# A change to a kernel

A Trainium2 kernel in raw Bass. Each change is traced through the code before it is run; then its result is given, and at the end why.

## The inputs

From the reference program:

~~~python
D_MODEL = 1024
BATCH = 1
SEQ = 512
DEPTH = 1
CTX_LEN = 256
GRID_W = 64
RET_HEADS = 8
RET_DK = 64
RET_DV = 64
QK_WIDTH = RET_HEADS * RET_DK
RET_WIDTH = RET_HEADS * RET_DV
RET_CHUNK = 128
ROPE_PAIRS_PER_AXIS = RET_DK // 4
ROPE_BASE = 10000.0
FNET_GROUPS = 4
FNET_GROUP_DIM = 128
FNET_WIDTH = FNET_GROUPS * FNET_GROUP_DIM
MIX_WIDTH = RET_WIDTH + FNET_WIDTH
Q_OFF = 0
K_OFF = Q_OFF + QK_WIDTH
V_OFF = K_OFF + QK_WIDTH
G_OFF = V_OFF + RET_WIDTH
F_OFF = G_OFF + RET_WIDTH
IN_WIDTH = F_OFF + FNET_WIDTH
PEER_HEADS = 8
PEER_D_KEY = 256
PEER_N_KEYS = 128
PEER_N_EXPERTS = PEER_N_KEYS * PEER_N_KEYS
PEER_TOPK = 16
PEER_BLOCK = 128
N_MOD = 6
EPS = 1e-6
kernel_name = 'hybrid_retention_fnet_peer_dit_layer'
_drawn_inputs = setup_inputs
def setup_inputs(seed: int = 0) -> dict:
    key = jax.random.key(seed)
    ks = jax.random.split(key, 24)
    f32 = jnp.float32
    def nrm(k, shape, scale):
        return jax.random.normal(k, shape, f32) * scale
    def gain(k, shape):
        return 1.0 + 0.05 * jax.random.normal(k, shape, f32)
    base_decay = -(5.0 + jnp.arange(RET_HEADS, dtype=f32)) * np.float32(np.log(2.0))
    return {
        'x': nrm(ks[0], (BATCH, SEQ, D_MODEL), 1.0),
        'c': nrm(ks[1], (BATCH, D_MODEL), 1.0),
        'ctx': nrm(ks[2], (BATCH, CTX_LEN, D_MODEL), 1.0),
        'c_ctx': nrm(ks[3], (D_MODEL,), 1.0),
        'w_ada': nrm(ks[4], (DEPTH, D_MODEL, N_MOD * D_MODEL), 0.5 * D_MODEL ** -0.5),
        'b_ada': nrm(ks[5], (DEPTH, N_MOD * D_MODEL), 0.01),
        'norm_pre_mix': gain(ks[6], (DEPTH, D_MODEL)),
        'norm_post_mix': gain(ks[7], (DEPTH, D_MODEL)),
        'w_in': nrm(ks[8], (DEPTH, D_MODEL, IN_WIDTH), D_MODEL ** -0.5),
        'ret_decay_fwd': base_decay[None, :] + nrm(ks[9], (DEPTH, RET_HEADS), 0.05),
        'ret_decay_bwd': base_decay[None, :] + nrm(ks[10], (DEPTH, RET_HEADS), 0.05),
        'ret_norm_gain': gain(ks[11], (DEPTH, RET_WIDTH)),
        'w_out': nrm(ks[12], (DEPTH, MIX_WIDTH, D_MODEL), MIX_WIDTH ** -0.5),
        'norm_pre_ffn': gain(ks[13], (DEPTH, D_MODEL)),
        'norm_post_ffn': gain(ks[14], (DEPTH, D_MODEL)),
        'peer_w_query': nrm(ks[15], (DEPTH, D_MODEL, PEER_HEADS * PEER_D_KEY), D_MODEL ** -0.5),
        'peer_sub_keys_1': nrm(ks[16], (DEPTH, PEER_N_KEYS, PEER_D_KEY // 2), (PEER_D_KEY // 2) ** -0.5),
        'peer_sub_keys_2': nrm(ks[17], (DEPTH, PEER_N_KEYS, PEER_D_KEY // 2), (PEER_D_KEY // 2) ** -0.5),
        'peer_u': nrm(ks[18], (DEPTH, PEER_N_EXPERTS, D_MODEL), D_MODEL ** -0.5),
        'peer_v': nrm(ks[19], (DEPTH, PEER_N_EXPERTS, D_MODEL), D_MODEL ** -0.5),
    }
def setup_inputs(seed=0):
    import zlib
    import numpy as np
    out = dict(_drawn_inputs(seed))
    spreads = {}
    factors = {'norm_post_ffn': 3.984}
    for name, (base, spread) in spreads.items():
        noise = np.random.default_rng([zlib.crc32(name.encode()), seed]).standard_normal(out[name].shape)
        drawn = base * np.exp(spread * noise) if base else spread * noise
        out[name] = jnp.asarray(drawn.astype(out[name].dtype))
    for name, factor in factors.items():
        out[name] = (out[name] * factor).astype(out[name].dtype)
    return out
~~~

## The kernel

This version passes the check below. Parts that the changes do not touch are left out, as marked.

~~~python
from contextlib import ExitStack
import math
import numpy as np
import concourse.bass as bass
from concourse import mybir
F32 = mybir.dt.float32
F32R = mybir.dt.float32r
U32 = mybir.dt.uint32
F16 = mybir.dt.float16
ALU = mybir.AluOpType
ACT = mybir.ActivationFunctionType
AX = mybir.AxisListType.X
P = 128
D = 1024
KC = D // P
N = 512
TB = N // P
# ... lines 18 to 21 left out
DH = 64
PAIRS = HEADS // 2
W512 = 512
GROUPS = 4
EPS = 1e-6
PH = 8
TOPK = 16
CAND = 64
PICKS = PH * TOPK
KEYS = 128
EB = 128
NEG = -3.0e38
RAW = 4
SPLIT = 4
PART_RING = 4
OUT_UNITS = ((0, 2), (0, 3), (1, 2), (1, 3), (0, 0), (0, 1), (1, 0), (1, 1))
Q_BANKS = (0, 1)
ND = 384
TD = ND // P
TOP_ORDER = (3, 0, 1, 2)
FIN_ORDER = (3, 0, 1, 2)
TOK_STEP = 8
STEPS = ND // TOK_STEP
PART_A = 54
EXP_AT = PART_A - 3
REST_DVE = PART_A + 2
PART_END = PART_A + STEPS // 7 * 8 + STEPS % 7
CHUNK = 64
CHUNK_STEPS = CHUNK // TOK_STEP
CHUNKS = ND // CHUNK
GRP = 8
GROUPS_V = EB // GRP
BUFS = 2
U_RING = 4
V_RING = 4
G_RING = 6
G_EARLY = 9
W_SCALE = 2.0 ** 14
# ... lines 60 to 67 left out
FIRST_W_AT = (EB - 9, EB - 7, EB - 4)
# ... lines 69 to 72 left out
def act_rows(b):
# ... lines 74 to 77 left out
    if b >= EB:
        return 1 if b < EB + V_ACT else 0
    late = PICKS - V_ACT - FIRST_ROWS - STEPS - 3 * (PART_END - PART_A - STEPS)
    return share(late, b - STORED_AT, EB - STORED_AT)
def mix_rows(b):
    return share(PICKS, b - MIX_V, EB - 4 - MIX_V) if MIX_V <= b < EB - 4 else 0
# ... lines 84 to 89 left out
def gathers_at():
    third = sum(SEARCH_ROWS[2])
    used = [19 + 5 * k // 4 for k in range(third)] + [34 + k for k in range(sum(SEARCH_ROWS[3]))]
    used += [PART_A - 2] * EARLY_ROWS + [b for b in range(PART_A, EB + V_ACT) for _ in range(act_rows(b))]
    first = []
    for k in range(PICKS):
        due = max(14 + k, used[k] - 5)
        behind = row_behind(k)
        first.append(due if behind is None else max(due, used[behind] + 2))
    return [[k for k in range(PICKS) if first[k] == b] for b in range(REST_DVE)]
C_C, C_BADA, C_NPM, C_NPF, C_POST, C_RET, C_DECP, C_DECH, C_END = 0, 16, 64, 72, 80, 96, 100, 108, 124
ROPE_KINDS = 6
def plan_units():
# ... lines 103 to 105 left out
    units += [("out", half * W512, j) for half, j in OUT_UNITS]
    units += [("q", c * P, 0) for c in range(2 * PH)]
    return units
def build(nc, x, ctxt, cols, w_ada, w_in, w_out, w_q, keys, u_t, u_nat, v_nat, rope, dft, dft_small, ident_in,
# ... lines 110 to 113 left out
    with es:
        def sem(name):
            return es.enter_context(nc.semaphore(name))
# ... lines 117 to 132 left out
        def small(name, shape, dt=F32):
            size = 4 * int(np.prod(shape))
            t = at(name, small_at[0], shape, dt)
            small_at[0] += -(-size // 64) * 64
            assert small_at[0] <= 229344
            return t
# ... lines 139 to 147 left out
        xs = at("xs", rC, [TB, D])
        dft_raw = at("dft_raw", rC, [2 * TB, N])
        x2 = at("x2", rC, [TB, D])
        ada_w = [at(f"ada_w{k}", rE + 8 * K * k if k < 4 else rF + 8 * K * (k - 4), [2 * D]) for k in range(KC)]
        mod_rows = at("mod_rows", rI, [2 * D])
        part_w = [at(f"part_w{i}", (rJ + 8 * K, rJ + 12 * K, rI + 8 * K, rI + 12 * K)[i], [D]) for i in range(PART_RING)]
        part_acc = [at(f"part_acc{g}", (rH if g < 2 else rF) + 4 * K * (g % 2), [D]) for g in range(4)]
        diag = at("diag", rG + 8 * K, [2, D])
# ... lines 156 to 158 left out
        gg_both = at("gg_both", rB + 8 * K, [2, D])
        gg_last = at("gg_last", rH + 4 * K, [D])
        raw = at("raw", rD, [RAW, D])
        blk_raw = [at(f"blk_raw{i}", (rD, rD + 4 * K, rC, rC + 4 * K)[i], [D]) for i in range(U_RING)]
        g_buf = at("g_buf", rD + 8 * K, [2, ND])
        row_at = (rH, rJ, rJ + 12 * K, rD + 12 * K, rC + 8 * K, rC + 12 * K, rJ + 8 * K, rE + 22 * K, rE + 26 * K)
        rows = [at(f"rows{i}", row_at[i], [D]) for i in range(G_EARLY)]
        ws_hi = [at(f"ws_hi{i}", rE + 8 * K * i, [D], F32R) for i in range(SPLIT)]
        ws_lo = [at(f"ws_lo{i}", rE + 8 * K * i + 4 * K, [D], F32R) for i in range(SPLIT)]
# ... lines 168 to 170 left out
        picks = at("picks", rE + 16 * K, [3, TB, PICKS])
# ... lines 172 to 174 left out
        cx = at("cx", rJ + 8 * K, [CB, D])
# ... lines 176 to 181 left out
        coef_hi = at("coef_hi", rE + 19 * K, [V_RING, ND], F32R)
        coef_lo = at("coef_lo", rE + 25 * K, [V_RING, ND], F32R)
        vs_hi = [at(f"vs_hi{i}", (rJ + 4 * K, rE, rE + 8 * K, rA + 16 * K)[i], [D], F32R) for i in range(V_RING)]
        vs_lo = [at(f"vs_lo{i}", (rJ + 4 * K, rE, rE + 8 * K, rA + 16 * K)[i] + 4 * K, [D], F32R) for i in range(V_RING)]
# ... lines 186 to 201 left out
        xn2 = at("xn2", rG, [TB, D])
        out_tmp = at("out_tmp", rF, [TB, D])
# ... lines 204 to 208 left out
        cpf = at("cpf", rB + 5 * K, [2, PICKS])
        cp_at = at("cp_at", rB + 6 * K, [5, PICKS], U32)
        w_stage = at("w_stage", rF, [2, EB, CHUNK])
        grp_g = at("grp_g", rF, [BUFS, GRP, ND])
        grp_w = at("grp_w", rF + 24 * K, [BUFS, CHUNKS, GRP, CHUNK])
        x2_back = at("x2_back", rI, [TB, D])
        fin = at("fin", rA, [TB, D])
        fin_sq = at("fin_sq", rD, [D])
        colp = small("colp", [C_END])
        ident = small("ident", [P])
        rope_sb = small("rope_sb", [TB, ROPE_KINDS, 32])
        csil = small("csil", [KC, 2])
        ones = small("ones", [P])
        mod2 = small("mod2", [4, KC])
        mod2_a = small("mod2_a", [KC])
        keys_sb = small("keys_sb", [2, KEYS])
        dfs_raw = small("dfs_raw", [2, P])
        dfs_hi = small("dfs_hi", [2, P], F32R)
        dfs_lo = small("dfs_lo", [2, P], F32R)
# ... lines 228 to 234 stand in the diff
        lgt = small("lgt", [6, 24])
        ck_pos = small("ck_pos", [2, CB])
        ck_dec = small("ck_dec", [2, CB, HEADS])
        delta = small("delta", [P])
        r_fwd = small("r_fwd", [P])
        r_bwd = small("r_bwd", [P])
        pos_rows = small("pos_rows", [2, P])
        chunk_dec = small("chunk_dec", [2, PAIRS])
        iota_b = small("iota_b", [P], F16)
# ... lines 244 to 247 left out
        cp = small("cp", [PICKS], U32)
        sm = small("sm", [TB * PH])
        ids = small("ids", [PICKS], U32)
        sp_w = small("sp_w", [PICKS])
        sp_act = small("sp_act", [PICKS])
        sp_coef = small("sp_coef", [PICKS])
        guard = small("guard", [1])
        junk = at("junk", rJ + 4 * K, [D])
        full2 = at("full2", rI, [2, N])
        junk2 = at("junk2", rB, [2, D])
        ps = es.enter_context(nc.psum_tensor("ps", [P, 8, 512], F32))
# ... lines 259 to 292 left out
        y_whole, ysq_done, yms_done, yrt_done, yrs_done, y_scaled = (
            sem("y_whole"), sem("ysq_done"), sem("yms_done"), sem("yrt_done"), sem("yrs_done"), sem("y_scaled"))
# ... lines 295 to 302 left out
        x2_out, x2_in, h2_done, ids_done = (
            sem("x2_out"), sem("x2_in"), sem("h2_done"), sem("ids_done"))
        rows_in = [sem(f"rows_in{i}") for i in range(G_EARLY)]
        rows_used, sp_w_done, sp_gelu, sp_coef_done = (
            sem("rows_used"), sem("sp_w_done"), sem("sp_gelu"), sem("sp_coef_done"))
        g_out = [sem("g_out0"), sem("g_out1")]
        cur_done, oh_done, w_mm, w_evac = sem("cur_done"), sem("oh_done"), sem("w_mm"), sem("w_evac")
        w_stored = [sem("w_stored0"), sem("w_stored1")]
        v_hi, v_lo, coef_done, coef_r, coef_l, v_mm = (
# ... lines 312 to 318 stand in the diff
            src = dram_k[kind].rearrange("(c p) n -> p c n", p=P)
            if kind == "q":
                return src[:, :, c0:c0 + P]
            return src[:, 2 * j:2 * j + 2, c0:c0 + W512]
        def unit_dst(n):
            t = raw[:, n % RAW, :]
            return t.rearrange("p (c n) -> p c n", c=KC if units[n][0] == "q" else 2)
        def slot(n):
            return n % 2 if 16 <= n < 20 else n % SPLIT
# ... lines 328 to 346 left out
        def _(sp):
            def load_unit(n):
                if n >= RAW:
                    sp.wait_ge(split_lo, n - RAW + 1)
                sp.dma_start(unit_dst(n), unit_src(n)).then_inc(raw_in[n % RAW], 16)
            def load_part(u):
                if u == 0:
                    sp.wait_ge(tr_done, 2 * KC)
                if u >= PART_RING:
                    sp.wait_ge(part_done, u - PART_RING + 1)
                g, kc = divmod(u, KC)
                sp.dma_start(part_w[u % PART_RING][:], w_ada[kc * P:(kc + 1) * P, (2 + g) * D:(3 + g) * D],
                             ).then_inc(part_in[u % PART_RING], 16)
            sp.dma_start(xs[:], x.rearrange("(b p) d -> p b d", p=P)).then_inc(x_in, 16)
            sp.dma_start(cx[:], ctxt.rearrange("(b p) d -> p b d", p=P)).then_inc(cx_in, 16)
            for kc in range(KC):
                sp.dma_start(ada_w[kc][:], w_ada[kc * P:(kc + 1) * P, 0:2 * D]).then_inc(ada_in[kc], 16)
            for n in range(n_units):
                if n == 8:
                    sp.dma_start(dft_raw[:], dft).then_inc(dft_in, 16)
                if n == 20 + RAW:
                    sp.wait_ge(dft_l, 4)
                    sp.dma_start(x2[:], x.rearrange("(b p) d -> p b d", p=P)).then_inc(x_again, 16)
# ... lines 370 to 373 left out
            sp.wait_ge(xn_done, 10)
            sp.dma_start(x2_dram.rearrange("(b p) d -> p b d", p=P), x2[:]).then_inc(x2_out, 16)
            def load_u(b):
                if b >= U_RING:
                    sp.wait_ge(u_lo, b - U_RING + 1)
                sp.dma_start(blk_raw[b % U_RING][:], u_t[b:b + 1, :, :].rearrange("a p n -> p (a n)"),
                             ).then_inc(blk_in[b % U_RING], 16)
            def store_w(chunk, piece):
                e = EB // CHUNK_STEPS
                dst = w_dram[chunk:chunk + 1, :, :].rearrange("a p n -> p (a n)")
                sp.dma_start(dst[:, piece * (e * CHUNK):(piece + 1) * (e * CHUNK)],
                             w_stage[:, chunk % 2, piece * e:(piece + 1) * e, :].rearrange("p b t -> p (b t)"),
                             ).then_inc(w_stored[chunk % 2], 16)
            def load_v(b):
                if b >= U_RING:
                    sp.wait_ge(v_lo, b - U_RING + 1)
                else:
                    sp.wait_ge(u_lo, EB - U_RING + b + 1)
                sp.dma_start(blk_raw[b % U_RING][:], v_nat[b * P:(b + 1) * P, :]).then_inc(blk_in[b % U_RING], 16)
            sp.wait_ge(split_lo, n_units - 3)
            load_u(0)
            sp.wait_ge(split_lo, n_units - 2)
            load_u(1)
            sp.wait_ge(x2_out, 16)
# ... lines 398 to 400 left out
            for b in range(EB):
                if b + U_RING < EB:
                    load_u(b + U_RING)
                else:
                    load_v(b + U_RING - EB)
                q = spreads_after(b)
                for _ in range(b >= PART_END or q is not None and q >= CHUNK_STEPS):
                    if stored < CHUNKS * CHUNK_STEPS:
                        if stored % CHUNK_STEPS == 0:
                            sp.wait_ge(w_evac, 2 * CHUNK_STEPS * (stored // CHUNK_STEPS + 1))
                        store_w(stored // CHUNK_STEPS, stored % CHUNK_STEPS)
                        stored += 1
            assert stored == CHUNKS * CHUNK_STEPS
            for half in range(2):
                sp.wait_ge(w_stored[half], 16 * CHUNK_STEPS * (CHUNKS // 2))
            for b in range(U_RING, EB):
                if b == 3 * U_RING:
# ... lines 418 to 426 stand in the diff
                      allow_small_or_imprecise_dtypes=True).then_inc(iotas, 1)
            pool.iota(iota_k[:], [[1, TOPK]], base=0, channel_multiplier=0,
                      allow_small_or_imprecise_dtypes=True).then_inc(iotas, 1)
            pool.iota(ck_pos[:, 0, :], [[-P, CB]], base=NCTX - 1, channel_multiplier=-1,
                      allow_small_or_imprecise_dtypes=True).then_inc(iotas, 1)
            pool.iota(ck_pos[:, 1, :], [[P, CB]], base=0, channel_multiplier=1,
                      allow_small_or_imprecise_dtypes=True).then_inc(iotas, 1)
            pool.iota(delta[:], [[1, P]], base=0, channel_multiplier=-1,
                      allow_small_or_imprecise_dtypes=True).then_inc(iotas, 1)
# ... lines 436 to 457 left out
            def gather(k):
                if row_behind(k) is not None:
                    pool.wait_ge(rows_used, row_behind(k) + 1)
                pool.indirect_dma_start(rows[row_slot(k)][:], None, u_nat if k < PICKS else v_nat,
                                        bass.IndirectOffsetOnAxis(ids[:, k % PICKS:k % PICKS + 1], 0),
                                        ).then_inc(rows_in[row_slot(k)], 16)
            begun = False
            placed = gathers_at()
            for b, due in enumerate(placed):
                rest(b)
                for k in due:
                    if not begun:
                        pool.wait_ge(ids_done, 1)
                        pool.wait_ge(x2_out, 16)
                        begun = True
# ... lines 473 to 483 stand in the diff
            act.dma_start(ident[:], ident_in).then_inc(ident_ld, 16)
            act.dma_start(rope_sb[:], rope).then_inc(rope_in, 16)
            act.dma_start(dfs_raw[:], dft_small).then_inc(tail_in, 16)
            act.dma_start(keys_sb[:], keys).then_inc(tail_in, 16)
            act.wait_ge(cols_in, 16)
            act.activation(csil[:].rearrange("p c t -> p (c t)"), colp[:, C_C:C_BADA], ACT.Silu).then_inc(silu_done, 1)
            act.activation(lgt[:, 0, :], colp[:, C_DECP:C_END], ACT.Exp).then_inc(lg_act, 1)
            act.wait_ge(lg_step, 1)
            act.activation(lgt[:, 2, :], lgt[:, 1, :], ACT.Ln).then_inc(lg_act, 1)
            def squares(srcs, to, first):
                for m, (src, bank) in enumerate(srcs):
                    if first + m:
                        act.wait_ge(sq_done, first + m)
                    act.activation(junk[:] if to is None else to, src, ACT.Square,
                                   accum_out=ss[:, bank:bank + 1]).then_inc(sq_done, 1)
# ... lines 499 to 503 left out
            act.activation(rs[:, 0:6], ss[:, 0:6], ACT.Sqrt).then_inc(rt_done, 1)
            act.wait_ge(ckd_done, 4)
            act.activation(ck_dec[:], ck_dec[:], ACT.Exp).then_inc(ret_act, 1)
            act.activation(chunk_dec[:].rearrange("p d c -> p (d c)"), lg[:, 0:2 * PAIRS], ACT.Exp,
                           scale=float(P)).then_inc(ret_act, 1)
# ... lines 509 to 517 left out
            act.activation(mod_rows[0:2, 0:D], ps[0:2, 0:2, :].rearrange("p a n -> p (a n)"),
# ... lines 519 to 531 left out
            def take_piece(p):
# ... lines 533 to 538 left out
                for cb in range(CB if p < 2 else 0):
                    src = ps[:, c_banks[p][cb], :]
                    act.activation([ck_sb, cv_sb][p][:, cb, :], src, ACT.Copy,
                                   scale=[DH ** -0.5, 1.0][p]).then_inc(proj_taken, 1)
# ... lines 543 to 589 left out
            def square(c2):
# ... lines 591 to 593 left out
                act.activation(ret_sq[:, c2 % 2, :], ps[:, 2 * c2 + 1, :], ACT.Square).then_inc(rsq_done, 1)
            act.wait_ge(dft1_done, 8)
            act.wait_ge(iotas, 7)
            for c2 in range(PAIRS):
                for d in range(2):
                    act.activation(dec_rows[:, c2, d, :], pos_rows[:, d, :], ACT.Exp,
                                   scale=lg[:, d * PAIRS + c2:d * PAIRS + c2 + 1]).then_inc(dec_done, 1)
            def root_ret(c2):
                act.wait_ge(rms_done, c2 + 1)
                act.activation(ret_rs[:, c2, :], ret_rs[:, c2, :], ACT.Sqrt).then_inc(rrt_done, 1)
# ... lines 604 to 630 left out
            act.activation(gg_last[:], gg_both[:, 1, :], ACT.Copy).then_inc(gg_step, 1)
            def square_y(tb):
                act.wait_ge(y_whole, tb + 1)
                if tb:
                    act.wait_ge(ysq_done, tb)
                act.activation(junk2[:, 0, :], y_banks[:, tb, :], ACT.Square,
                               accum_out=ss[:, tb:tb + 1]).then_inc(ysq_done, 1)
            def root_y(tb):
                act.wait_ge(yms_done, tb + 1)
                act.activation(rs[:, tb:tb + 1], ss[:, tb:tb + 1], ACT.Sqrt).then_inc(yrt_done, 1)
            def square_x(tb):
# ... lines 642 to 644 left out
                act.activation(junk2[:, 1, :], x2[:, tb, :], ACT.Square, accum_out=ss[:, 4 + tb:5 + tb]).then_inc(xsq_done, 1)
            def root_x(tb):
                act.wait_ge(xms_done, tb + 1)
                act.activation(rs[:, 4 + tb:5 + tb], ss[:, 4 + tb:5 + tb], ACT.Sqrt).then_inc(xrt_done, 1)
# ... lines 649 to 680 left out
            def load_first_g(piece):
                k = slice(piece * GRP // 2, (piece + 1) * GRP // 2)
                act.dma_start(grp_g[:, 0, k, :].rearrange("p k n -> p (k n)"),
                              g_dram[:, k.start * ND:k.stop * ND]).then_inc(grp_in[0], 16)
            def load_first_w(piece):
                a = slice(2 * piece, 2 * piece + 2)
# ... lines 687 to 695 left out
            def take_w(q):
# ... lines 697 to 700 left out
                for r in range(2):
                    t0 = TOK_STEP * k + 4 * r
                    src = ps[:, 2 + r, :].rearrange("p (t b) -> p b t", t=4)
                    act.activation(w_stage[:, chunk % 2, :, t0:t0 + 4], src, ACT.Copy,
                                   scale=1.0 / W_SCALE).then_inc(w_evac, 1)
            def round_v(b):
                act.wait_ge(blk_in[b % U_RING], 16 * ((EB + b) // U_RING + 1))
                if b == 0:
                    act.wait_ge(oh_done, STEPS)
                elif b == 1:
                    act.wait_ge(act_done, EB - 1)
                elif b < V_RING:
                    act.wait_ge(act_done, EB)
                else:
                    act.wait_ge(v_mm, b - V_RING + 1)
                act.activation(vs_hi[b % V_RING][:], blk_raw[b % U_RING][:], ACT.Copy).then_inc(v_hi, 1)
                act.wait_ge(coef_done, b + 1)
                act.activation(coef_hi[:, b % V_RING, :], coef[:, b % 2, :], ACT.Copy).then_inc(coef_r, 1)
# ... lines 719 to 722 left out
            for b in range(EB):
                if b + 2 < EB:
# ... lines 725 to 737 left out
                if b == EB - 2:
                    round_v(0)
            for b in range(EB):
                if b:
                    round_v(b)
                if b == MIX_V - 1:
                    act.wait_ge(rows_used, PICKS)
                    act.activation(sp_act[:], sp_act[:], ACT.Gelu).then_inc(sp_gelu, 1)
                if b % GRP == 0 and b // GRP + BUFS - 1 < GROUPS_V:
                    if b // GRP + BUFS - 1 == GROUPS_V - 1:
# ... lines 748 to 767 stand in the diff
            steps = [0]
            def lgs(ins):
                steps[0] += 1
                ins.then_inc(lg_step, 1)
                dve.wait_ge(lg_step, steps[0])
            dve.wait_ge(lg_act, 1)
            lgs(dve.tensor_scalar(lgt[:, 1, :], lgt[:, 0, :], -1.0, 1.0, ALU.mult, ALU.add))
            lgs(dve.tensor_scalar(lgt[:, 3, :], lgt[:, 1, :], -1.0, 1.0, ALU.mult, ALU.add))
            lgs(dve.tensor_scalar(lgt[:, 4, :], lgt[:, 3, :], 0.0, None, ALU.is_equal))
            lgs(dve.tensor_tensor(lgt[:, 3, :], lgt[:, 3, :], lgt[:, 4, :], ALU.add))
# ... lines 778 to 793 left out
            for h in range(HEADS):
                dve.wait_ge(exp_step, h + 1)
                dve.scalar_tensor_tensor(mask[:, h, :], r_fwd[:], lg[:, 8 + h:9 + h], mask[:, h, :], ALU.mult,
                                         ALU.add).then_inc(expo_done, 1)
            dve.wait_ge(sq_done, 6)
            dve.tensor_scalar(ss[:, 0:6], ss[:, 0:6], 1.0 / D, EPS, ALU.mult, ALU.add).then_inc(ms_done, 1)
            dve.wait_ge(rt_done, 1)
            dve.reciprocal(rs[:, 0:6], rs[:, 0:6]).then_inc(rs_done, 1)
            dve.wait_ge(rs_done, 1)
            for tb in range(TB):
                dve.tensor_scalar(xs[:, tb, :], xs[:, tb, :], rs[:, tb:tb + 1], None, ALU.mult).then_inc(xn_done, 1)
            for tb in range(CB):
                dve.tensor_scalar(cx[:, tb, :], cx[:, tb, :], rs[:, TB + tb:TB + tb + 1], None, ALU.mult).then_inc(xn_done, 1)
            msteps = [0]
            def modulation(bank, bada, gain):
                sh = ps[:, bank, 0:2 * KC].rearrange("p (c t) -> p c t", t=2)
                sc = ps[:, bank, 2 * KC:4 * KC].rearrange("p (c t) -> p c t", t=2)
                dve.tensor_tensor(mod_b[:], sh, colp[:, bada:bada + KC].unsqueeze(2).broadcast_to([P, KC, 2]),
                                  ALU.add).then_inc(mod_step, 1)
                dve.tensor_tensor(mod_t[:], sc, colp[:, bada + KC:bada + 2 * KC].unsqueeze(2).broadcast_to([P, KC, 2]),
                                  ALU.add).then_inc(mod_step, 1)
                msteps[0] += 2
                dve.wait_ge(mod_step, msteps[0])
                dve.scalar_tensor_tensor(mod_a[:], mod_t[:], 1.0,
                                         colp[:, gain:gain + KC].unsqueeze(2).broadcast_to([P, KC, 2]),
                                         ALU.add, ALU.mult).then_inc(mod_step, 1)
# ... lines 820 to 825 left out
            dve.tensor_copy(mod_rows[0:2, D:2 * D], ps[0:2, 2:4, :].rearrange("p a n -> p (a n)")).then_inc(rows_out, 1)
# ... lines 827 to 835 left out
            def modulated(kc):
                for m, t in ((2 * kc, xT), (2 * kc + 1, cxT)):
# ... lines 838 to 840 left out
                    dve.tensor_scalar(t[:, kc, :], t[:, kc, :], mod_a[:, kc, m % 2:m % 2 + 1],
                                      mod_b[:, kc, m % 2:m % 2 + 1], ALU.mult, ALU.add).then_inc(full_done, 1)
# ... lines 843 to 845 left out
            def add_parts(i):
                for u in part_group(i):
# ... lines 848 to 852 left out
                    else:
                        dve.wait_ge(part_done, u)
                        dve.scalar_tensor_tensor(part_acc[g][:], part_w[u % PART_RING][:], csil[:, kc, 0:1],
                                                 part_acc[g][:], ALU.mult, ALU.add).then_inc(part_done, 1)
# ... lines 857 to 866 left out
            def rope(t, kind, tbs):
                for tb in tbs:
# ... lines 869 to 882 left out
                    dve.tensor_tensor(t[:, tb, :], rope_tmp[:, s, 0, :], rope_tmp[:, s, 1, :], ALU.add).then_inc(rope_step, 1)
# ... lines 884 to 898 left out
            def scan(d):
# ... lines 900 to 902 left out
                for n in range(TB):
# ... lines 904 to 910 left out
                    for a in range(2):
                        own = blocks_of(ps[:, n, :], a)
                        if n:
                            ins = dve.tensor_tensor(blocks_of(new, a), blocks_of(new, a), own, ALU.add)
# ... lines 915 to 918 left out
            for p in range(n_proj + 1):
                for j in range(4 if 0 < p < n_proj else 0):
# ... lines 921 to 930 left out
                    if p == 4 and j == 0:
                        dve.wait_ge(mod2_sum, 1)
                        dve.tensor_tensor(mod2[:].rearrange("p g c -> p (g c)"), ps[:, 4, 0:4 * KC],
                                          colp[:, C_BADA + 2 * KC:C_BADA + 6 * KC], ALU.add).then_inc(mod2_step, 1)
                        dve.wait_ge(mod2_step, 1)
                        dve.scalar_tensor_tensor(mod2_a[:], mod2[:, 2, :], 1.0, colp[:, C_NPF:C_NPF + KC], ALU.add,
# ... lines 937 to 992 left out
            def mean_square(c2):
                dve.wait_ge(rsum_done, c2 + 1)
                dve.tensor_scalar(ret_rs[:, c2, :], ps[:, 6, :], 1.0 / DH, EPS, ALU.mult, ALU.add).then_inc(rms_done, 1)
# ... lines 996 to 1050 left out
            def mean_y(tb):
                dve.wait_ge(ysq_done, tb + 1)
                dve.tensor_scalar(ss[:, tb:tb + 1], ss[:, tb:tb + 1], 1.0 / D, EPS, ALU.mult, ALU.add).then_inc(yms_done, 1)
            def mean_x(tb):
                dve.wait_ge(xsq_done, tb + 1)
                dve.tensor_scalar(ss[:, 4 + tb:5 + tb], ss[:, 4 + tb:5 + tb], 1.0 / D, EPS, ALU.mult,
                                  ALU.add).then_inc(xms_done, 1)
                dve.wait_ge(xrt_done, tb + 1)
                dve.reciprocal(rs[:, 4 + tb:5 + tb], rs[:, 4 + tb:5 + tb]).then_inc(xrs_done, 1)
            dve.wait_ge(x_again, 16)
            dve.wait_ge(gg_step, 4)
            for tb in range(TB):
                mean_y(tb)
                dve.wait_ge(yrt_done, tb + 1)
                dve.reciprocal(rs[:, tb:tb + 1], rs[:, tb:tb + 1]).then_inc(yrs_done, 1)
                dve.wait_ge(yrs_done, tb + 1)
                dve.scalar_tensor_tensor(out_tmp[:, tb, :], y_banks[:, tb, :], rs[:, tb:tb + 1], gg_both[:, 0, :], ALU.mult,
                                         ALU.mult).then_inc(y_scaled, 1)
                dve.wait_ge(y_scaled, tb + 1)
                dve.tensor_tensor(x2[:, tb, :], x2[:, tb, :], out_tmp[:, tb, :], ALU.add).then_inc(x2_done, 1)
# ... lines 1071 to 1074 left out
                dve.tensor_scalar(xn2[:, tb, :], x2[:, tb, :], rs[:, 4 + tb:5 + tb], None, ALU.mult).then_inc(xn_done, 1)
            for m in range(KC + 1):
                if m < KC:
# ... lines 1078 to 1081 left out
                    dve.tensor_scalar(full2[:, m % 2, :], ps[:, 2 + m % 4, :], mod2_a[:, m:m + 1], mod2[:, 1, m:m + 1],
                                      ALU.mult, ALU.add).then_inc(full_done, 1)
# ... lines 1084 to 1126 left out
            def act_row(k):
                dve.wait_ge(rows_in[row_slot(k)], 16 * (row_turn(k) + 1))
                dve.tensor_tensor_reduce(rows[row_slot(k)][:], rows[row_slot(k)][:], wide, 1.0, 0.0, ALU.mult, ALU.add,
                                         sp_act[:, k:k + 1]).then_inc(rows_used, 1)
            def search(tb, k, between):
                if tb not in TOP_ORDER[0:2]:
                    best_keys((tb,), (k,), [(h, a) for h in range(PH) for a in range(2)], between)
                first, second = tv[k][:, 0, :, :], tv[k][:, 1, :, :]
                for i0, i1, at0, width in ((0, 1, 0, 16), (1, 4, 16, 8), (4, 8, 40, 4), (8, 16, 56, 1)):
                    shape = [P, PH, i1 - i0, width]
                    dst = cand[:, :, at0:at0 + (i1 - i0) * width].rearrange("p h (i j) -> p h i j", j=width)
                    step(dve.tensor_tensor(dst, first[:, :, i0:i1].unsqueeze(3).broadcast_to(shape),
                                           second[:, :, 0:width].unsqueeze(2).broadcast_to(shape), ALU.add), i0 == 8)
                top16([cand[:, h, :] for h in range(PH)], [first[:, h, :] for h in range(PH)],
                      [cp[:, h * TOPK:(h + 1) * TOPK] for h in range(PH)], PH, between)
                step(dve.tensor_scalar(cp_at[:, 0, :], cp[:], 56, 2, ALU.is_ge, ALU.mult))
                step(dve.scalar_tensor_tensor(cp_at[:, 1, :], cp[:], 40, cp_at[:, 0, :], ALU.is_ge, ALU.add))
                step(dve.scalar_tensor_tensor(cp_at[:, 2, :], cp[:], 16, cp_at[:, 1, :], ALU.is_ge, ALU.add))
                step(dve.tensor_tensor(cp_at[:, 3, :], low_bits[:].broadcast_to([P, PICKS]), cp_at[:, 2, :],
# ... lines 1146 to 1153 left out
                step(dve.tensor_copy(sm[:, 0:PH], first[:, :, 0]))
                for half in range(2):
                    step(dve.tensor_tensor(eq.rearrange("p h k a -> p (h k) a"),
                                           cpf[:, half, :].unsqueeze(2).broadcast_to([P, PICKS, TOPK]),
                                           (iota_k if half else row_start)[:].unsqueeze(1).broadcast_to([P, PICKS, TOPK]),
                                           ALU.is_equal if half else ALU.is_ge))
                    step(dve.tensor_tensor(eq, eq, tif[:, half, :, :].unsqueeze(2).broadcast_to([P, PH, TOPK, TOPK]),
                                           ALU.mult))
                    step(dve.tensor_reduce(picks[:, half, tb, :], eq.rearrange("p h k a -> p (h k) a"), AX, ALU.add))
                    between()
                step(dve.tensor_tensor(picks[:, 2, tb, :].rearrange("p (h k) -> p h k", h=PH), first,
# ... lines 1165 to 1173 left out
            for i, tb in enumerate(TOP_ORDER):
                search(tb, i % 2, rows_between(SEARCH_ROWS[i]))
                if tb == TD:
                    dve.scalar_tensor_tensor(ids[:], picks[:, 0, tb, :], 128.0, picks[:, 1, tb, :], ALU.mult,
                                             ALU.add).then_inc(ids_done, 1)
# ... lines 1179 to 1181 left out
            dve.tensor_reduce(sm[:], picks[:, 2, :, :].rearrange("p b (h k) -> p (b h) k", h=PH), AX,
                              ALU.add).then_inc(soft_step, 1)
# ... lines 1184 to 1189 left out
            dve.tensor_copy(sp_w[:], picks[:, 2, TD, :]).then_inc(sp_w_done, 1)
# ... lines 1191 to 1220 left out
            def mix_row(k):
                g = PICKS + k
                dve.wait_ge(rows_in[row_slot(g)], 16 * (row_turn(g) + 1))
                if k == 0:
                    dve.wait_ge(rows_used, PICKS)
                    ins = dve.tensor_scalar(wide, rows[row_slot(g)][:], sp_coef[:, 0:1], None, ALU.mult)
                else:
                    dve.wait_ge(rows_used, g)
                    ins = dve.scalar_tensor_tensor(wide, rows[row_slot(g)][:], sp_coef[:, k:k + 1], wide, ALU.mult, ALU.add)
                ins.then_inc(rows_used, 1)
# ... lines 1231 to 1239 left out
            for b in range(PART_A, EB):
# ... lines 1241 to 1247 left out
            def coefficients(b):
# ... lines 1249 to 1251 left out
                if b >= 2:
                    dve.wait_ge(coef_l, b - 1)
# ... lines 1254 to 1256 left out
            def rests(b):
                p = b % V_RING
                dve.wait_ge(v_hi, b + 1)
                dve.tensor_tensor(vs_lo[p][:], blk_raw[b % U_RING][:], vs_hi[p][:].bitcast(F32),
                                  ALU.subtract).then_inc(v_lo, 1)
                dve.wait_ge(coef_r, b + 1)
                dve.tensor_tensor(coef_lo[:, p, :], coef[:, b % 2, :], coef_hi[:, p, :].bitcast(F32),
                                  ALU.subtract).then_inc(coef_l, 1)
            for b in range(EB):
                coefficients(b)
                rests(b)
                some_rows(act_rows(EB + b))
                if b == MIX_V:
                    dve.wait_ge(sp_gelu, 1)
                    dve.tensor_tensor(sp_coef[:], sp_act[:], sp_w[:], ALU.mult).then_inc(sp_coef_done, 1)
                    dve.wait_ge(sp_coef_done, 1)
                mix_some(mix_rows(b))
            assert rows_done[0] == PICKS
# ... lines 1275 to 1290 stand in the diff
                pe.matmul(o, lh, rh, start=start, stop=False, skip_group_check=True)
                pe.matmul(o, lh, rl, start=False, stop=False, skip_group_check=True)
                return pe.matmul(o, ll, rh, start=False, stop=stop, skip_group_check=True)
            def ada_chunk(kc):
                pe.wait_ge(ada_in[kc], 16)
                for n in range(4):
                    last = pe.matmul(ps[0:2, n, :], csil[:, kc, :], ada_w[kc][:, n * 512:(n + 1) * 512],
                                     start=kc == 0, stop=kc == KC - 1)
                last.then_inc(ada_used, 1)
            def transposed(kc):
# ... lines 1301 to 1340 left out
            def sum_parts(first, last):
                if first == 0:
# ... lines 1343 to 1346 left out
                for u in range(first, last):
# ... lines 1348 to 1352 left out
            def states(d):
# ... lines 1354 to 1359 left out
                for c2 in range(PAIRS):
                    col = slice(c2 * P, (c2 + 1) * P)
                    for jb in range(CB):
                        pe.matmul(ps[:, 0, col], ck_w[d][:, jb, col], cv_sb[:, jb, col], start=jb == 0,
                                  stop=jb == CB - 1)
                for n in range(TB - 1):
                    for c2 in range(PAIRS):
                        col = slice(c2 * P, (c2 + 1) * P)
                        last = pe.matmul(ps[:, 1 + n, col], k_w[d][:, n, col],
                                         v_sb[:, n if d == 0 else TB - 1 - n, col], start=True, stop=True)
                last.then_inc(st_done, 1)
            for p in range(n_proj):
                for j in range(4):
# ... lines 1373 to 1381 left out
                    for r, (th, tl, tb, bank) in enumerate(rows_of):
# ... lines 1383 to 1389 left out
                        for kk in range(2):
                            kc = 2 * j + kk
                            if p == 4:
                                col = slice(tb * P, (tb + 1) * P)
                                last = split_mm(ps[:, bank, :], hi[:, kk, col], lo[:, kk, col], th[:, kc, :],
                                                tl[:, kc, :], kc == 0, kc == KC - 1)
                                continue
                            last = split_mm(ps[:, bank, :], th[:, kc, tb * P:(tb + 1) * P], tl[:, kc, tb * P:(tb + 1) * P],
# ... lines 1398 to 1406 left out
            def dft1(g):
                for t in range(2):
# ... lines 1409 to 1415 left out
                    for tb in range(TB):
                        last = split_mm(ps[:, bank, :], f_hi[:, tb, g * P:(g + 1) * P], f_lo[:, tb, g * P:(g + 1) * P],
                                        dft_hi[:, TB * t + tb, :], dft_lo[:, TB * t + tb, :], tb == 0, tb == TB - 1)
                    last.then_inc(dft1_done, 1)
            def dft2(g):
                pe.wait_ge(y_l, 2 * g + 2)
                for t in range(2):
                    last = split_mm(ps[:, 2 * g, :], dfs_hi[:, t, :], dfs_lo[:, t, :], y_hi[:, g % 2, t, :],
# ... lines 1424 to 1434 left out
            def score(h):
                r = slice(64 * (h % 2), 64 * (h % 2) + 64)
# ... lines 1437 to 1440 left out
                for c in range(TB):
                    tok = slice(c * P, (c + 1) * P)
                    last = pe.matmul(ps[:, 2 * (h % 3), tok], kT[r, h // 2, tok], qT[r, h // 2, tok], start=True,
                                     stop=True)
                last.then_inc(sc_done, 1)
            def outputs(c2):
# ... lines 1447 to 1449 left out
                for d in range(2):
                    for c in range(TB):
                        tok = slice(c * P, (c + 1) * P)
                        pe.matmul(bank[:, tok], state[d][:, c if d == 0 else TB - 1 - c, c2, :],
                                  q_dec[:, c2 % 2, d, tok], start=d == 0 and c == 0, stop=False,
                                  skip_group_check=True)
                pe.wait_ge(msc_done, 2 * c2 + 2)
                for h in (2 * c2, 2 * c2 + 1):
                    a = h % 2
                    for c in range(TB):
                        tok = slice(c * P, (c + 1) * P)
                        last = pe.matmul(ps[64 * a:64 * a + 64, 2 * c2 + 1, tok], v_sb[:, c, h * DH:(h + 1) * DH],
                                         scores[:, h, tok], start=False, stop=True, skip_group_check=True)
# ... lines 1463 to 1491 left out
            def out_part(s, tb, start, stop):
                half, j = OUT_UNITS[s - 20]
                hi, lo = unit_k(s)
                mh, ml = (ret_hi, ret_lo) if j < 2 else (four_hi, four_lo)
                for kk in range(2):
                    kc = (2 * j + kk) % 4
                    last = split_mm(ps[:, 2 * tb + half, :], mh[:, kc, tb * P:(tb + 1) * P], ml[:, kc, tb * P:(tb + 1) * P],
# ... lines 1499 to 1548 left out
            def query_part(m, kc):
# ... lines 1550 to 1552 left out
                last = split_mm(ps[:, Q_BANKS[m % 2], :], hi[:, kc, :], lo[:, kc, :], hT_hi[:, kc, :],
# ... lines 1554 to 1569 left out
            def products(b, p, free):
# ... lines 1571 to 1575 left out
                for kc in range(KC):
                    last = split_mm(ps[:, p, 0:ND], hi[:, kc, :], lo[:, kc, :], hT_hi[:, kc, 0:ND], hT_lo[:, kc, 0:ND],
# ... lines 1578 to 1595 left out
            for r in range(3):
                for tb in range(TD):
# ... lines 1598 to 1600 left out
            def part(j, blk, q, free):
# ... lines 1602 to 1606 left out
            def q0(j):
                return j // 8 * 7 + j % 8
            for j in range(16):
                part(j, PART_A + j, q0(j), 2 * q0(j) if q0(j) else None)
            with pe.Fori(1, STEPS // 14) as i:
                for j in range(16):
                    part(j, 16 * i + (PART_A + j), 14 * i + q0(j), 28 * i + 2 * q0(j))
            for j in range(STEPS // 14 * 16, PART_END - PART_A):
                part(j, PART_A + j, q0(j), 2 * q0(j))
# ... lines 1616 to 1635 stand in the diff
                mix_experts(p, p, first=p == 0)
# ... lines 1637 to 1644 stand in the diff
    col_ids = np.tile(np.arange(GRID_W, dtype=np.float32), rows)
    pairs = DH // 4
    freqs = (np.float32(10000.0) ** (-np.arange(pairs, dtype=np.float32) / np.float32(pairs))).astype(np.float32)
    ang = np.concatenate([row_ids[:, None] * freqs, col_ids[:, None] * freqs], axis=-1).astype(np.float32)
    cos, sin = np.cos(ang).astype(np.float32), np.sin(ang).astype(np.float32)
    s = np.float32(DH ** -0.5)
    kinds = np.stack([cos, -sin, sin, cos * s, -sin * s, sin * s], axis=1)
    rope = np.ascontiguousarray(kinds.reshape(TB, P, ROPE_KINDS, 32).transpose(1, 0, 2, 3))
    t = np.arange(N)
# ... lines 1654 to 1657 left out
    small = np.stack([np.cos(a), -np.sin(a)], axis=1) / 256.0
    f = np.float32
    return rope, np.ascontiguousarray(big.astype(f)), np.ascontiguousarray(small.astype(f)), np.eye(P, dtype=f)
def layout(x, c, ctx, c_ctx, w_ada, b_ada, norm_pre_mix, norm_post_mix, w_in, ret_decay_fwd, ret_decay_bwd,
           ret_norm_gain, w_out, norm_pre_ffn, norm_post_ffn, peer_w_query, peer_sub_keys_1, peer_sub_keys_2,
           peer_u, peer_v):
    def col(a, n):
        return np.asarray(a).reshape(n, P).T
    cc = np.stack([col(c[0], KC), col(c_ctx, KC)], axis=2).reshape(P, 2 * KC)
# ... lines 1667 to 1669 left out
    cols = np.concatenate([cc, col(b_ada[0], 6 * KC), col(norm_pre_mix[0], KC), col(norm_pre_ffn[0], KC),
                           col(norm_post_mix[0], KC), col(norm_post_ffn[0], KC), col(ret_norm_gain[0], PAIRS), dec_pairs,
                           dec_heads], axis=1)
    keys = np.stack([np.asarray(peer_sub_keys_1)[0].T, np.asarray(peer_sub_keys_2)[0].T], axis=1)
    u_t = np.asarray(peer_u)[0].reshape(EB, P, KC, P).transpose(0, 3, 2, 1).reshape(EB, P, D)
# ... lines 1675 to 1679 left out
def kernel(**inputs):
# ... lines 1681 to 1685 left out
    out = nc.dram_tensor("out", [N, D], F32, kind="ExternalOutput").ap()
    g_dram = nc.dram_tensor("g_dram", [P, EB * ND + 1024], F32).ap()
    w_dram = nc.dram_tensor("w_dram", [CHUNKS, P, EB * CHUNK], F32).ap()
    x2_dram = nc.dram_tensor("x2_dram", [N, D], F32).ap()
    build(nc, **args, out=out, g_dram=g_dram, w_dram=w_dram, x2_dram=x2_dram)
    r = run_bass_kernel_spmd(nc, [arrays], core_ids=[0])
    return r.results[0]["out"].reshape(1, N, D)
~~~

## The check

Each version is built for the chip and then run in the instruction-level simulator with its race detector on. The run must end, and the outputs must be finite and agree with the reference within bounds. A version can fail by a data race, a semaphore race, a deadlock, NaN or inf, wrong values, a read of memory that it has not written, or a refusal by the build. The simulator fills memory that was never written with NaN and refuses most reads of bytes that still belong to an earlier tile.

## Change 1, to the kernel above

~~~diff
--- before.py
+++ after.py
@@ -228,7 +228,7 @@
         mod_a = small("mod_a", [KC, 2])
         mod_b = small("mod_b", [KC, 2])
         mod_t = small("mod_t", [KC, 2])
-        ss = small("ss", [8])
+        ss = small("ss", [16])
         rs = small("rs", [8])
         blocks = small("blocks", [P])
         lg = small("lg", [24])
@@ -312,7 +312,7 @@
             sem("v_hi"), sem("v_lo"), sem("coef_done"), sem("coef_r"), sem("coef_l"), sem("v_mm"))
         grp_in = [sem(f"grp_in{i}") for i in range(BUFS)]
         v_whole, out_done = sem("v_whole"), sem("out_done")
-        fin_done = [sem("fin_dve"), sem("fin_pool")]
+        fin_done = sem("fin_done")
         dram_k = {"in": w_in, "out": w_out, "q": w_q}
         def unit_src(n):
             kind, c0, j = units[n]
@@ -418,9 +418,11 @@
                     sp.dma_start(x2_back[:], x2_dram.rearrange("(b p) d -> p b d", p=P)).then_inc(x2_in, 16)
                 load_v(b)
             for i, tb in enumerate(FIN_ORDER):
-                sp.wait_ge(fin_done[1 - i % 2], i // 2 + 1)
-                sp.dma_start(out.rearrange("(b p) d -> p b d", p=P)[:, tb, :], fin[:, tb, :]).then_inc(out_done, 16)
-            sp.wait_ge(out_done, 16 * TB)
+                for h in range(2):
+                    part = slice(h * 512, h * 512 + 512)
+                    sp.wait_ge(fin_done, 2 * i + h + 1)
+                    sp.dma_start(out.rearrange("(b p) d -> p b d", p=P)[:, tb, part], fin[:, tb, part]).then_inc(out_done, 16)
+            sp.wait_ge(out_done, 32 * TB)
         @block.gpsimd
         def _(pool):
             pool.iota(iota_b[:], [[1, P]], base=0, channel_multiplier=0,
@@ -473,11 +475,6 @@
                     gather(k)
             for k in range(sum(len(due) for due in placed), 2 * PICKS):
                 gather(k)
-            for i in (0, 2):
-                tb = FIN_ORDER[i]
-                pool.wait_ge(x2_in, 16)
-                pool.wait_ge(y_scaled, TB + i + 1)
-                pool.tensor_tensor(fin[:, tb, :], fin[:, tb, :], x2_back[:, tb, :], ALU.add).then_inc(fin_done[1], 1)
         @block.scalar
         def _(act):
             act.dma_start(colp[:], cols).then_inc(cols_in, 16)
@@ -748,20 +745,18 @@
                         for half in range(2):
                             act.wait_ge(g_out[half], 16 * (EB // 2))
                     load_group(b // GRP + BUFS - 1)
-            def root(i, tb):
-                act.wait_ge(yms_done, TB + i + 1)
-                act.activation(rs[:, tb:tb + 1], ss[:, tb:tb + 1], ACT.Sqrt).then_inc(yrt_done, 1)
             act.wait_ge(v_lo, EB)
             for i, tb in enumerate(FIN_ORDER):
-                if tb < TD:
-                    act.wait_ge(v_whole, tb + 1)
-                else:
-                    act.wait_ge(rows_used, 2 * PICKS)
-                if i:
-                    act.wait_ge(ysq_done, TB + i)
-                act.activation(fin_sq[:], ps[:, 2 * tb:2 * tb + 2, :].rearrange("p a n -> p (a n)"), ACT.Square,
-                               accum_out=ss[:, tb:tb + 1]).then_inc(ysq_done, 1)
-                root(i, tb)
+                for h in range(2):
+                    if tb < TD:
+                        act.wait_ge(v_whole, 2 * tb + h + 1)
+                    else:
+                        act.wait_ge(rows_used, 2 * PICKS)
+                    act.wait_ge(ysq_done, TB + 2 * i + h)
+                    act.activation(fin_sq[:, 0:512], ps[:, 2 * tb + h, :], ACT.Square,
+                                   accum_out=ss[:, 2 * tb + h:2 * tb + h + 1]).then_inc(ysq_done, 1)
+                act.wait_ge(yms_done, TB + i + 1)
+                act.activation(rs[:, tb:tb + 1], rs[:, tb:tb + 1], ACT.Sqrt, scale=1.0 / D).then_inc(yrt_done, 1)
         @block.vector
         def _(dve):
             dve.wait_ge(silu_done, 1)
@@ -1275,16 +1270,24 @@
             assert mixed[0] == PICKS
             dve.wait_ge(x2_in, 16)
             for i, tb in enumerate(FIN_ORDER):
-                dve.wait_ge(ysq_done, TB + i + 1)
-                dve.tensor_scalar(ss[:, tb:tb + 1], ss[:, tb:tb + 1], 1.0 / D, EPS, ALU.mult, ALU.add).then_inc(yms_done, 1)
+                def gained(h):
+                    part = slice(h * 512, h * 512 + 512)
+                    dve.wait_ge(ysq_done, TB + 2 * i + h + 1)
+                    dve.tensor_tensor(fin[:, tb, part], ps[:, 2 * tb + h, :], gg_last[:, part],
+                                      ALU.mult).then_inc(y_scaled, 1)
+                gained(0)
+                dve.wait_ge(ysq_done, TB + 2 * i + 2)
+                dve.scalar_tensor_tensor(rs[:, tb:tb + 1], ss[:, 2 * tb:2 * tb + 1], D * EPS, ss[:, 2 * tb + 1:2 * tb + 2],
+                                         ALU.add, ALU.add).then_inc(yms_done, 1)
+                gained(1)
                 dve.wait_ge(yrt_done, TB + i + 1)
                 dve.reciprocal(rs[:, tb:tb + 1], rs[:, tb:tb + 1]).then_inc(yrs_done, 1)
                 dve.wait_ge(yrs_done, TB + i + 1)
-                dve.scalar_tensor_tensor(fin[:, tb, :], ps[:, 2 * tb:2 * tb + 2, :].rearrange("p a n -> p (a n)"),
-                                         rs[:, tb:tb + 1], gg_last[:], ALU.mult, ALU.mult).then_inc(y_scaled, 1)
-                if i % 2:
-                    dve.wait_ge(y_scaled, TB + i + 1)
-                    dve.tensor_tensor(fin[:, tb, :], fin[:, tb, :], x2_back[:, tb, :], ALU.add).then_inc(fin_done[0], 1)
+                dve.wait_ge(y_scaled, TB + 2 * i + 2)
+                for h in range(2):
+                    part = slice(h * 512, h * 512 + 512)
+                    dve.scalar_tensor_tensor(fin[:, tb, part], fin[:, tb, part], rs[:, tb:tb + 1], x2_back[:, tb, part],
+                                             ALU.mult, ALU.add).then_inc(fin_done, 1)
         @block.tensor
         def _(pe):
             def split_mm(o, lh, ll, rh, rl, start, stop):
@@ -1616,20 +1619,19 @@
             with pe.Fori(PART_END // 2, EB // 2) as i:
                 for p in range(2):
                     products(2 * i + p, p, 2 * i + (p - 1))
-            def mix_experts(b, p, first=False, final=False):
+            def mix_half(p, tb, half, start, stop):
+                tok = slice(tb * P, (tb + 1) * P)
+                col = slice(half * 512, half * 512 + 512)
+                return split_mm(ps[:, 2 * tb + half, :], coef_hi[:, p, tok], coef_lo[:, p, tok], vs_hi[p][:, col],
+                                vs_lo[p][:, col], start, stop)
+            def mix_experts(b, p, first=False):
                 pe.wait_ge(coef_l, b + 1)
                 for tb in (1, 2, 0) if first else range(TD):
                     if first and tb == 0:
                         pe.wait_ge(gelu_done, EB)
                     for half in range(2):
-                        tok = slice(tb * P, (tb + 1) * P)
-                        col = slice(half * 512, half * 512 + 512)
-                        last = split_mm(ps[:, 2 * tb + half, :], coef_hi[:, p, tok], coef_lo[:, p, tok],
-                                        vs_hi[p][:, col], vs_lo[p][:, col], first, final)
-                    if final:
-                        last.then_inc(v_whole, 1)
-                if not final:
-                    last.then_inc(v_mm, 1)
+                        last = mix_half(p, tb, half, first, False)
+                last.then_inc(v_mm, 1)
             pe.wait_ge(w_evac, 2 * STEPS)
             pe.wait_ge(oh_done, STEPS)
             for p in range(V_RING):
@@ -1637,8 +1639,13 @@
             with pe.Fori(1, EB // V_RING - 1) as i:
                 for p in range(V_RING):
                     mix_experts(V_RING * i + p, p)
-            for p in range(V_RING):
-                mix_experts(EB - V_RING + p, p, final=p == V_RING - 1)
+            for tb in range(TD):
+                for half in range(2):
+                    for p in range(V_RING):
+                        if tb == 0 and half == 0:
+                            pe.wait_ge(coef_l, EB - V_RING + p + 1)
+                        last = mix_half(p, tb, half, False, p == V_RING - 1)
+                    last.then_inc(v_whole, 1)
 def tables():
     rows = N // GRID_W
     row_ids = np.repeat(np.arange(rows, dtype=np.float32), GRID_W)
~~~

### Trace

1. Hunks in order.
   - `ss` goes from `[8]` to `[16]`.
   - `fin_done` becomes one semaphore instead of two.
   - SP's output loop stores halves and waits for `32 * TB`.
   - The Pool adds of `x2_back` are removed.
   - ACT's final squares go per bank into `ss[:, 2*tb+h]`, and the root becomes `rs` to `rs` with `scale=1.0 / D`.
   - DVE's tail becomes `gained(0)`, a sum into `rs`, `gained(1)`, a reciprocal, then two scale-and-add halves.
   - PE gets `mix_half`, `mix_experts` loses `final`, and the last four blocks run bank by bank with `v_whole` per bank.

2. Space. `small` computes `size = 4 * prod` and rounds up to 64. The old `ss` was 32 bytes, rounded to 64; the new one is 64 bytes, also 64. No later address moves. The final columns used are 2*tb+h, from 0 to 7, inside 16.

3. PE counts. `mix_experts` runs for blocks 0 to 3, then in `pe.Fori(1, EB // V_RING - 1)` for i = 1 to 30, blocks 4 to 123. That makes 124 increments of `v_mm`. Formerly blocks 124 to 126 added three more. Does a printed wait need them? `round_v(b)` has `act.wait_ge(v_mm, b - V_RING + 1)`, and b = 127 asks for 124. It is met by block 123, before the tail. No other printed line waits on `v_mm`; lines 1249 to 1256 of `coefficients` are partly left out.

4. PE tail operands. At tb = 0, half = 0 the tail waits for `coef_l` 125, 126, 127, 128 as p goes 0 to 3. `rests(b)` writes `vs_lo` and then `coef_lo`, and only the second increments `coef_l`; DVE is a strict FIFO and `rests` waits `coef_r` in between. `coef_r` follows `coef_hi` on ACT, and DVE waits `v_hi` before reading `vs_hi`. So each slot p holds block 124+p when first read. Later tb and halves read the same slots, which nothing refills: block 127 is the last `round_v`, and there is no block 128.

5. Could the tail wait close a cycle? Producing `coef_l` = 128 needs `round_v(127)`, which needs `v_mm` 124 and `coef_done` 128. `load_v(127)` needs `v_lo` 124, a DVE count. None of these printed waits asks for a tail matmul, so the chain ends in PE work already issued.

6. Accumulation. Block 0 starts each of banks 0 to 5 with `first`, one group per bank. The tail passes `start=False` throughout, so each bank adds four more blocks of three products. `stop` at p = 3 does not change the data; the Trainium skill's PSUM page says `last_mm` has no observable effect. Each bank still receives blocks 0 to 127 exactly once.

7. `v_whole` values. The loop visits (0,0), (0,1), (1,0), up to (2,1), giving 1 to 6. ACT waits `2 * tb + h + 1`: tb 0 asks for 1 and 2, tb 2 asks for 5 and 6. The increment sits on the bank's last matmul, and matmuls complete in program order. PE continues into bank 1 while ACT reads bank 0, and these are different banks.

8. Same-bank access by ACT and DVE: is it possible that both read one bank together? `gained(h)` waits `TB + 2*i + h + 1` on `ysq_done`. The final squares raise it from 4. For i = 0 the values are 5 after bank 6 and 6 after bank 7. DVE reads bank 6 after 5, while ACT is on bank 7. For i = 1, `gained(0)` waits 7 and reads bank 0 after its square; ACT may then be on bank 1. At i = 3 the waits are 11 and 12 for banks 4 and 5. Each of banks 0 to 5 passes PE to ACT to DVE by semaphore, so the collision hazard of the PSUM page does not arise there. Bank pair 6, 7 for tb = 3 is guarded by `rows_used` 2 * PICKS = 256, the final `mix_row`.

9. ACT's own waits. It asks for `ysq_done` at 4, 5, then 6, 7, up to 11; each is the count before its next square. This orders the rewrites of `fin_sq[:, 0:512]`. `fin_sq` lies at rD over `blk_raw[0]`, whose last readers are `round_v` on ACT itself and `rests` on DVE; `act.wait_ge(v_lo, EB)` covers both, since `rests` waits `v_hi` before it raises `v_lo`.

10. The statistic. DVE waits `TB + 2*i + 2`, then writes `rs = ss[2tb] + D*EPS + ss[2tb+1]`. ACT waits `yms_done` `TB + i + 1`, one increment per i, and computes sqrt(rs / D) = sqrt(mean square + EPS). DVE waits `yrt_done`, takes the reciprocal in place, and waits `yrs_done` before using it as a scalar. That wait is what the Vector page's stale scalar warning requires. The old `rs` and `ss` contents were consumed in the earlier y/x norms, behind those semaphore chains.

11. Does a later square overwrite a column still needed? Tiles use columns 6,7, then 0,1, then 2,3, then 4,5: all disjoint. `rs` columns 3, 0, 1, 2 are disjoint as well.

12. Final arithmetic. `gained` gives y*gain into `fin`; `y_scaled` starts from 4 and gains two per tile, so the wait `TB + 2*i + 2` means both halves have landed. The last instruction forms fin*rs + x2_back, equal to the old product plus residual. The two halves are disjoint. `x2_in` is waited before the loop. Pool no longer has a share, and no printed wait remains on `fin_done[1]`.

13. Legality. `tensor_tensor` has one PSUM and one SBUF input, both 512 wide. `scalar_tensor_tensor` with [P, 1] inputs and an immediate is ordinary, all in SBUF. The Sqrt input and output are the same [P, 1] column, with an immediate scale.

14. `fin` addresses. `fin` spans rA to rA + 16 K and `vs_hi[3]` starts at rA + 16 K, so early `fin` writes for tb = 3 during the PE tail miss its operands. The other `vs` slots are in rJ and rE, coefficients in rE. `gg_last` at rH + 4 K sits after `rows0`, which fills only rH to rH + 4 K.

15. SP. `fin_done` rises 1 to 8 from DVE only, and SP waits 2*i + h + 1, so each store follows its half. Eight stores add 128, and `32 * TB` is 128. Only the total is waited for, so shared DMA increments cannot mislead it. Column slices 0:512 and 512:1024 cover the output.

16. Weighing. Every printed count agrees and no bank is shared at once. The riskiest new access is DVE reading bank 2*tb while ACT and PE work nearby; `dve.wait_ge(ysq_done, TB + 2 * i + h + 1)` closes it. The remaining doubt is a left-out wait on `v_mm`. The forecast is a pass.

Verdict before the run: it passes the check (chance of passing: 92 in 100).

### Result

The version passed the check. It also gave the right result on a Trainium2 chip.

## Why change 1 passed

A near version failed with a data race:

~~~text
PsumBankConflict: PSUM bank conflict (core 0): Activation READ(ps) and the earlier DVE READ(ps) both use PSUM bank 6, partitions 0-31, and nothing orders them: the earlier instruction is DVE instruction #2036 and engine Activation is only synchronized with DVE instructions through #2034.
Prior Instruction I-7830 : DVE TensorTensor wait:S[rows_used]>=256 out=[dt.float32@fin_165_set+3072:[[4096, 128], [1, 1024]]] in=[dt.float32@ps_set+3072:[[4096, 128], [1, 1024]], dt.float32@gg_last_86_set:[[1024, 128], [1, 1024]]] op=AluOpType.mult  update:S[y_scaled]++1
[cut]
~~~

From that version to this one (the hunks that bear on the fault; 6 others are left out):

~~~diff
--- before.py
+++ after.py
@@ -747,18 +746,16 @@
                             act.wait_ge(g_out[half], 16 * (EB // 2))
                     load_group(b // GRP + BUFS - 1)
-            def root(i, tb):
-                act.wait_ge(yms_done, TB + i + 1)
-                act.activation(rs[:, tb:tb + 1], ss[:, tb:tb + 1], ACT.Sqrt).then_inc(yrt_done, 1)
             act.wait_ge(v_lo, EB)
             for i, tb in enumerate(FIN_ORDER):
-                if tb < TD:
-                    act.wait_ge(v_whole, tb + 1)
-                else:
-                    act.wait_ge(rows_used, 2 * PICKS)
-                if i:
-                    act.wait_ge(ysq_done, TB + i)
-                act.activation(fin_sq[:], ps[:, 2 * tb:2 * tb + 2, :].rearrange("p a n -> p (a n)"), ACT.Square,
-                               accum_out=ss[:, tb:tb + 1]).then_inc(ysq_done, 1)
-                root(i, tb)
+                for h in range(2):
+                    if tb < TD:
+                        act.wait_ge(v_whole, 2 * tb + h + 1)
+                    else:
+                        act.wait_ge(rows_used, 2 * PICKS)
+                    act.wait_ge(ysq_done, TB + 2 * i + h)
+                    act.activation(fin_sq[:, 0:512], ps[:, 2 * tb + h, :], ACT.Square,
+                                   accum_out=ss[:, 2 * tb + h:2 * tb + h + 1]).then_inc(ysq_done, 1)
+                act.wait_ge(yms_done, TB + i + 1)
+                act.activation(rs[:, tb:tb + 1], rs[:, tb:tb + 1], ACT.Sqrt, scale=1.0 / D).then_inc(yrt_done, 1)
         @block.vector
         def _(dve):
@@ -1274,18 +1271,20 @@
             dve.wait_ge(x2_in, 16)
             for i, tb in enumerate(FIN_ORDER):
-                if tb < TD:
-                    dve.wait_ge(v_whole, tb + 1)
-                else:
-                    dve.wait_ge(rows_used, 2 * PICKS)
-                dve.tensor_tensor(fin[:, tb, :], ps[:, 2 * tb:2 * tb + 2, :].rearrange("p a n -> p (a n)"), gg_last[:],
-                                  ALU.mult).then_inc(y_scaled, 1)
-                dve.wait_ge(ysq_done, TB + i + 1)
-                dve.tensor_scalar(ss[:, tb:tb + 1], ss[:, tb:tb + 1], 1.0 / D, EPS, ALU.mult, ALU.add).then_inc(yms_done, 1)
+                def gained(h):
+                    part = slice(h * 512, h * 512 + 512)
+                    dve.wait_ge(ysq_done, TB + 2 * i + h + 1)
+                    dve.tensor_tensor(fin[:, tb, part], ps[:, 2 * tb + h, :], gg_last[:, part],
+                                      ALU.mult).then_inc(y_scaled, 1)
+                gained(0)
+                dve.wait_ge(ysq_done, TB + 2 * i + 2)
+                dve.scalar_tensor_tensor(rs[:, tb:tb + 1], ss[:, 2 * tb:2 * tb + 1], D * EPS, ss[:, 2 * tb + 1:2 * tb + 2],
+                                         ALU.add, ALU.add).then_inc(yms_done, 1)
+                gained(1)
                 dve.wait_ge(yrt_done, TB + i + 1)
                 dve.reciprocal(rs[:, tb:tb + 1], rs[:, tb:tb + 1]).then_inc(yrs_done, 1)
                 dve.wait_ge(yrs_done, TB + i + 1)
-                dve.wait_ge(y_scaled, TB + i + 1)
-                for h in range(FIN_PARTS):
-                    part = slice(h * D // FIN_PARTS, (h + 1) * D // FIN_PARTS)
+                dve.wait_ge(y_scaled, TB + 2 * i + 2)
+                for h in range(2):
+                    part = slice(h * 512, h * 512 + 512)
                     dve.scalar_tensor_tensor(fin[:, tb, part], fin[:, tb, part], rs[:, tb:tb + 1], x2_back[:, tb, part],
                                              ALU.mult, ALU.add).then_inc(fin_done, 1)
~~~

The place most open to failure is two engines reading one PSUM bank in the final tail: ACT squares `ps[:, 2 * tb + h, :]` while DVE multiplies the same bank by `gg_last`. The line that keeps it right is `dve.wait_ge(ysq_done, TB + 2 * i + h + 1)` in `gained(h)`: the count rises when the square of that very bank completes, so DVE enters a bank only after ACT has left it. For tb = 3 the counts are 5 for bank 6 and 6 for bank 7.

The near version let DVE read both banks after `dve.wait_ge(rows_used, 2 * PICKS)`, the same condition ACT waited for. Its message names that `TensorTensor`, with `wait:S[rows_used]>=256`, against an Activation read on bank 6; the Activation instruction itself is cut, and is likely the `ACT.Square` over `2 * tb:2 * tb + 2`. The rule comes from the message and from the Trainium skill's PSUM page: two engines on one bank and quadrant collide, reads against reads included.

Splitting the square by bank, with one `ysq_done` step each, lets DVE multiply one bank while ACT squares the next. `v_whole` per bank likewise keeps PE's writes off the bank being squared.

The trace in hindsight. The forecast was right. Step 8 decided it: it asked whether ACT and DVE could read one bank together and closed that with the per-bank counts 5, 6, 7, and 11, 12 for banks 4 and 5, all of which recount correctly. Step 7 closed PE against ACT.

The counts recount: 124 increments of `v_mm`, six of `v_whole`, and eight stores giving 128.

Step 3 left a doubt on left-out lines of `coefficients`; the completed run settles that nothing there waits for the removed increments. Step 10's "earlier y/x norms" rests partly on left-out lines, and the pass shows no race there.

To carry over. When a change lets two engines read the same matmul result in PSUM, check bank by bank that a semaphore raised by the first reader's completion precedes the second reader, even though both only read.
